# A change to a kernel

A Trainium2 kernel in Tile. Each change is traced through the code before it is run; then its result is given, and at the end why.

## The inputs

From the reference program:

~~~python
D_MODEL = 1024
BATCH = 1
SEQ = 256
DEPTH = 2
N_EVEN = (DEPTH + 1) // 2
N_ODD = DEPTH // 2
D_FF = 2816
RMS_EPS = 1e-6
MIX_WIDTH = D_MODEL
GMLP_WIDTH = MIX_WIDTH // 2
GMLP_GROUPS = 4
GMLP_GROUP_DIM = GMLP_WIDTH // GMLP_GROUPS
GMLP_CHUNK = 128
MOBA_WIDTH = MIX_WIDTH - GMLP_WIDTH
MOBA_HEAD_DIM = 128
MOBA_HEADS = MOBA_WIDTH // MOBA_HEAD_DIM
MOBA_BLOCK = 256
MOBA_TOPK = 3
MOBA_Q_CHUNK = 64
ROPE_THETA = 500000.0
ROT_DIM = MOBA_HEAD_DIM // 4
HYB_IN_WIDTH = 2 * GMLP_WIDTH + 3 * MOBA_WIDTH
CONV_WIDTH = 3
CONV_DIM = D_MODEL
NEG_INF = -1e30
kernel_name = 'hybrid_gmlp_moba_shortconv_macaron'
_drawn_inputs = setup_inputs
def setup_inputs(seed: int = 0) -> dict:
    key = jax.random.key(seed)
    ks = jax.random.split(key, 16)
    def nrm(k, shape, fan_in):
        return jax.random.normal(k, shape, jnp.float32) * (fan_in ** -0.5)
    def gain(k, shape):
        return 1.0 + 0.02 * jax.random.normal(k, shape, jnp.float32)
    return {
        'x': jax.random.normal(ks[0], (BATCH, SEQ, D_MODEL), jnp.float32),
        'positions': jnp.broadcast_to(jnp.arange(SEQ, dtype=jnp.int32)[None, :], (BATCH, SEQ)),
        'ffn_norm': gain(ks[1], (DEPTH, 2, D_MODEL)),
        'ffn_w_gate': nrm(ks[2], (DEPTH, 2, D_MODEL, D_FF), D_MODEL),
        'ffn_w_up': nrm(ks[3], (DEPTH, 2, D_MODEL, D_FF), D_MODEL),
        'ffn_w_down': nrm(ks[4], (DEPTH, 2, D_FF, D_MODEL), D_FF),
        'mix_norm': gain(ks[5], (DEPTH, D_MODEL)),
        'hyb_w_in': nrm(ks[6], (N_EVEN, D_MODEL, HYB_IN_WIDTH), D_MODEL),
        'gmlp_v_norm': gain(ks[7], (N_EVEN, GMLP_WIDTH)),
        'gmlp_w_s': nrm(ks[8], (N_EVEN, GMLP_GROUPS, GMLP_CHUNK, GMLP_CHUNK), GMLP_CHUNK),
        'gmlp_b_s': 1.0 + 0.1 * jax.random.normal(ks[9], (N_EVEN, GMLP_GROUPS, GMLP_CHUNK), jnp.float32),
        'hyb_w_out': nrm(ks[10], (N_EVEN, MIX_WIDTH, D_MODEL), MIX_WIDTH),
        'conv_w_in': nrm(ks[11], (N_ODD, D_MODEL, 3 * CONV_DIM), D_MODEL),
        'conv_w': nrm(ks[12], (N_ODD, CONV_WIDTH, CONV_DIM), CONV_WIDTH),
        'conv_w_out': nrm(ks[13], (N_ODD, CONV_DIM, D_MODEL), CONV_DIM),
        'final_norm': gain(ks[14], (D_MODEL,)),
    }
def setup_inputs(seed=0):
    import zlib
    import numpy as np
    out = dict(_drawn_inputs(seed))
    spreads = {}
    factors = {'ffn_norm': 2.903, 'gmlp_v_norm': 24.603, 'final_norm': 8.257, 'gmlp_b_s': 3.157}
    for name, (base, spread) in spreads.items():
        noise = np.random.default_rng([zlib.crc32(name.encode()), seed]).standard_normal(out[name].shape)
        drawn = base * np.exp(spread * noise) if base else spread * noise
        out[name] = jnp.asarray(drawn.astype(out[name].dtype))
    for name, factor in factors.items():
        out[name] = (out[name] * factor).astype(out[name].dtype)
    return out
~~~

## The kernel

This version passes the check below. Parts that the changes do not touch are left out, as marked.

~~~python
import math
from contextlib import ExitStack
import numpy as np
import concourse.bass as bass
import concourse.tile as tile
from concourse import mybir
from concourse._compat import with_exitstack
F32 = mybir.dt.float32
FR = mybir.dt.float32r
I32 = mybir.dt.int32
AF = mybir.ActivationFunctionType
ALU = mybir.AluOpType
AX = mybir.AxisListType
PSUM = bass.MemoryType.PSUM
P = 128
S = 256
NT = S // P
D = 1024
KB = D // P
FF = 2816
FB = FF // P
EPS = 1e-6
H = 4
HD = 128
HALF = 16
NEG = -1e30
RAW_BUFS = 5
HI_BUFS = 4
LO_BUFS = 4
AHEAD = 3
ORDER = "nnsnsnsnssnsnsnsnsnssnsssn"
class Item:
    def __init__(self, loads, split, sums=(), drop=None):
        self.loads, self.sums, self.split = loads, sums, split
        self.drop = [split] if drop is None else drop
class Weights:
    def __init__(self, nc, pool, items):
        self.nc, self.pool, self.items = nc, pool, items
        self.src = [load for item in items for load in item.loads]
        self.shapes = {name: tuple(src.shape) for name, src in self.src if src is not None}
        self.loaded = self.highs = self.lows = self.used = 0
        self.raw, self.parts, self.queue = {}, {}, []
        self.free = [f"raw{i}" for i in range(RAW_BUFS)]
    def load_piece(self, i, s, e):
        name, src = self.src[i]
        if name not in self.raw:
            tag = self.free.pop(0)
            shape = list(src.shape) if src is not None else [P, 4, 512]
            self.raw[name] = self.pool.tile(shape, F32, tag=tag, bufs=1, name="raw"), tag
            self.loaded = i + 1
        if src is not None:
            self.nc.sync.dma_start(self.raw[name][0][:, s:e], src[:, s:e])
    def load(self):
        while self.loaded < len(self.src) and self.free:
            src = self.src[self.loaded][1]
            self.load_piece(self.loaded, 0, 0 if src is None else src.shape[1])
    def tile(self, i):
        return self.raw[self.items[i].split][0]
    def part(self, i, tag):
        parts = self.parts.setdefault(i, {})
        if tag not in parts:
            parts[tag] = self.pool.tile(list(self.tile(i).shape), FR, tag=tag,
                                        bufs=HI_BUFS if tag == "whi" else LO_BUFS, name=f"{tag}{i}")
        return parts[tag]
    def sum(self, i):
        for dst, x, y, op in self.items[i].sums:
            self.nc.vector.tensor_tensor(self.raw[dst][0], self.raw[x][0], self.raw[y][0], op=op)
    def high(self, i, s, e):
        self.nc.scalar.activation(self.part(i, "whi")[:, s:e], self.tile(i)[:, s:e], AF.Copy)
        self.highs = i + 1
    def low(self, i, s, e):
        hi, lo, raw = self.part(i, "whi"), self.part(i, "wlo"), self.tile(i)
        self.nc.vector.tensor_tensor(lo[:, s:e], raw[:, s:e], hi[:, s:e].bitcast(F32), op=ALU.subtract)
        self.lows = i + 1
        if e == raw.shape[1]:
            for name in self.items[i].drop:
                self.free.append(self.raw.pop(name)[1])
            self.load()
    def afterwards(self, fn):
        self.queue.append(fn)
    def catch_up(self):
        n = min(len(self.items), self.used + AHEAD)
        while self.highs < n:
            self.sum(self.highs)
            self.high(self.highs, 0, self.tile(self.highs).shape[1])
        self.flush(min(len(self.items), self.used + AHEAD - 1))
    def flush(self, n=None):
        while self.lows < (self.highs if n is None else n):
            self.low(self.lows, 0, self.tile(self.lows).shape[1])
        queue, self.queue = self.queue, []
        for fn in queue:
            fn()
    def next(self, later=False):
        i = self.used
        self.used += 1
        if not later:
            self.catch_up()
        parts = self.parts.pop(i)
        return parts["whi"], parts["wlo"]
@with_exitstack
def block_kernel(ctx: ExitStack, tc: tile.TileContext, a, out):
    nc = tc.nc
    const = ctx.enter_context(tc.tile_pool(name="const", bufs=1))
    wpool = ctx.enter_context(tc.tile_pool(name="w", bufs=1))
    act = ctx.enter_context(tc.tile_pool(name="act", bufs=1))
    psum = ctx.enter_context(tc.tile_pool(name="psum", bufs=1, space=PSUM))
    ctx.enter_context(tc.manual_schedule())
    turns = {"ps": 0, "m": 0}
    def ps(i=None):
        if i is None:
            i = turns["ps"] = (turns["ps"] + 1) % 3
        return psum.tile([P, 2, 512], F32, tag=f"ps{i}", bufs=1, name="ps")
    def misc(i=None):
        if i is None:
            i = turns["m"] = (turns["m"] + 1) % 2
        return psum.tile([P, 512], F32, tag=f"m{i}", bufs=1, name="misc")
    def cols(w):
        return w.rearrange("(kb p) c -> p kb c", p=P)
    names = iter(range(1 << 20))
    def chunk(src):
        name = next(names)
        return Item([(name, src)], name)
    def plain_unit(g, u, c):
        for w in (g, u):
            for k in range(0, KB, 4):
                yield chunk(w[:, k:k + 4, c])
    def sum_unit(g, u, c):
        b11, b12, b21, b22, t = (next(names) for _ in range(5))
        lo, hi = slice(0, 4), slice(4, 8)
        yield Item([(b11, g[:, lo, c])], b11, drop=[])
        yield Item([(b12, u[:, lo, c]), (t, None)], t, [(t, b11, b12, ALU.subtract)])
        yield Item([(b22, u[:, hi, c])], b11, [(b12, b12, b22, ALU.add), (b11, b11, b12, ALU.subtract)], drop=[])
        yield Item([], b22)
        yield Item([], b12)
        yield Item([(b21, g[:, hi, c])], b21, drop=[])
        yield Item([], b11, [(b11, b11, b21, ALU.add)], drop=[b11, b21])
    def unit_cols(j):
        return slice(256 + j * 512, 256 + (j + 1) * 512)
    def ffn_items(l, s, natural):
# ... lines 140 to 142 left out
        plain = (i for j in (0, 2, 4) for i in plain_unit(g, u, unit_cols(j)))
        sums = (i for j in (1, 3) for i in sum_unit(g, u, unit_cols(j)))
        for c in ORDER:
            yield next(plain if c == "n" else sums)
        if natural:
            for c in range(2):
                for f in range(0, FB, 4):
                    yield chunk(d[:, f:min(f + 4, FB), c * 512:(c + 1) * 512])
        else:
            for dp in range(KB // 2):
                for f in range(0, FB, 8):
                    yield chunk(d[:, f:min(f + 8, FB), dp * 256:(dp + 1) * 256])
    def all_items():
        yield from ffn_items(0, 0, False)
        w = cols(a["hyb_w_in"][0])
        u = 0
        for c in (2, 3, 1, None, 4, None):
# ... lines 160 to 162 left out
            else:
                for k in range(0, KB, 4):
                    yield chunk(w[:, k:k + 4, c * 512:(c + 1) * 512])
        w = cols(a["hyb_w_out"][0])
# ... lines 167 to 178 left out
    W = Weights(nc, wpool, list(all_items()))
    ident = const.tile([P, P], F32, name="ident")
# ... lines 181 to 183 left out
    ones = const.tile([P, P], F32, name="ones")
    nc.vector.memset(ones, 1.0)
    causal = const.tile([P, NT * P], F32, name="causal")
# ... lines 187 to 189 left out
    warm = const.tile([P, 1], F32, name="warm")
    gains = {}
    def gain_rows(dma, sources):
        rows = act.tile([P, P], F32, tag="rows", bufs=2, name="rows")
# ... lines 194 to 198 left out
        def columns():
            m = misc(1)
            nc.tensor.transpose(m[:, :P], rows, ident)
            g = const.tile([P, r0], F32, name=f"gains_{sources[0][0]}")
            nc.vector.tensor_copy(g, m[:, :r0])
            c = 0
            for name, v in sources:
                gains[name] = g[:, c:c + v.shape[0]]
                c += v.shape[0]
        return columns
    def gain(name, i):
        return gains[name][:, i:i + 1]
    def mm_t(dst, w, x, start, stop):
        whi, wlo = w
        nc.tensor.matmul(dst, whi, x, start=start, stop=False, skip_group_check=True)
        nc.tensor.matmul(dst[:, :S], wlo, x[:, :S], start=False, stop=stop, skip_group_check=True)
    def mm_run(dst, ws, xs, start, stop):
        n = len(xs)
        for k in range(0, n, 2):
            for i in (k, k + 1):
                nc.tensor.matmul(dst, ws[i][0], xs[i], start=start and i == 0, stop=False, skip_group_check=True)
            for i in (k, k + 1):
                nc.tensor.matmul(dst[:, :S], ws[i][1], xs[i][:, :S], start=False, stop=stop and i == n - 1,
                                 skip_group_check=True)
    def mm_s(dst, w, x, start, stop):
        whi, wlo = w
        nc.tensor.matmul(dst[:, :S], whi, x[:, :S], start=start, stop=False, skip_group_check=True)
        nc.tensor.matmul(dst[:, :S], whi, x[:, S:], start=False, stop=False, skip_group_check=True)
        nc.tensor.matmul(dst[:, :S], wlo, x[:, :S], start=False, stop=stop, skip_group_check=True)
    def mm_n(dst, x, w, start, stop):
        (whi, wlo), (xhi, xlo) = w, x
        nc.tensor.matmul(dst, xhi, whi, start=start, stop=False, skip_group_check=True)
        nc.tensor.matmul(dst, xhi, wlo, start=False, stop=False, skip_group_check=True)
        nc.tensor.matmul(dst, xlo, whi, start=False, stop=stop, skip_group_check=True)
    def rsqrt(dst, src, scale, bias=EPS):
        n = src.shape[-1]
        def tmp(name, dtype=F32):
            return act.tile([P, n], dtype, tag=f"rs_{name}{n}", bufs=1, name=f"rs_{name}")
        v, h, q, z = tmp("v"), tmp("h", I32), tmp("q"), tmp("z")
        nc.vector.tensor_scalar(v, src, scale, bias, op0=ALU.mult, op1=ALU.add)
        nc.vector.tensor_scalar(h, v.bitcast(I32), 1, None, op0=ALU.logical_shift_right)
        nc.vector.tensor_scalar(h, h, -1.0, float(0x5F1FFFF9), op0=ALU.mult, op1=ALU.add)
        y = h.bitcast(F32)
        k = 0.375
        nc.vector.scalar_tensor_tensor(q, y, -0.703952253 * k, y, op0=ALU.mult, op1=ALU.mult)
        nc.vector.tensor_tensor(q, q, v, op=ALU.mult)
        nc.vector.scalar_tensor_tensor(z, q, 0.703952253 * 2.38924456 * k, y, op0=ALU.add, op1=ALU.mult)
        nc.vector.scalar_tensor_tensor(q, z, 1.0 / (k * k), z, op0=ALU.mult, op1=ALU.mult)
        nc.vector.tensor_tensor(q, q, v, op=ALU.mult)
        nc.vector.scalar_tensor_tensor(q, q, -10.0 / 3.0, q, op0=ALU.add, op1=ALU.mult)
        nc.vector.scalar_tensor_tensor(dst, q, 5.0, z, op0=ALU.add, op1=ALU.mult)
    def rsqrt_root(dst, src, scale, bias):
        v, q, y = (act.tile([P, 1], F32, tag=f"rr_{name}", bufs=1, name=f"rr_{name}") for name in "vqy")
        nc.scalar.activation(y, src, AF.Sqrt, scale=scale, bias=bias)
        nc.vector.tensor_scalar(v, src, scale, bias, op0=ALU.mult, op1=ALU.add)
        nc.vector.reciprocal(y, y)
        nc.vector.scalar_tensor_tensor(q, y, -0.5, y, op0=ALU.mult, op1=ALU.mult)
        nc.vector.tensor_tensor(q, q, v, op=ALU.mult)
        nc.vector.scalar_tensor_tensor(dst, q, 1.5, y, op0=ALU.add, op1=ALU.mult)
    def half(t, b):
        return t[:, b * S:(b + 1) * S]
    xT = [const.tile([P, 2 * S], F32, name=f"xT{c}") for c in range(KB // 2)]
    class Norm:
        def __init__(self, gain_of):
            self.gain_of = gain_of
            self.x = [None] * KB
            self.acc = act.tile([P, 2 * S], F32, tag="acc", bufs=1, name="acc")
            self.sums = self.rstd = self.rbc = None
        def parts(self, c, src):
            for b in range(2):
                d = 2 * c + b
                self.x[d] = act.tile([P, 2 * S], FR, tag=f"x{d}", name=f"x{d}")
                nc.scalar.activation(half(self.x[d], 0), half(src, b), AF.Copy, scale=self.gain_of(d))
            for b in range(2):
                d = 2 * c + b
                hi, lo = half(self.x[d], 0), half(self.x[d], 1)
                nc.vector.scalar_tensor_tensor(lo, half(src, b), self.gain_of(d), hi.bitcast(F32),
                                               op0=ALU.mult, op1=ALU.subtract)
        def squares(self, c):
            if c == 0:
                nc.scalar.activation(self.acc, xT[c], AF.Square)
            else:
                sq = act.tile([P, 2 * S], F32, tag="sq", bufs=1, name="sq")
                nc.scalar.activation(sq, xT[c], AF.Square)
                nc.vector.tensor_tensor(self.acc, self.acc, sq, op=ALU.add)
            if c == KB // 2 - 1:
                self.sums = act.tile([P, S], F32, tag="sums", bufs=1, name="sums")
                nc.vector.tensor_tensor(self.sums, half(self.acc, 0), half(self.acc, 1), op=ALU.add)
        def column(self):
            m = misc()
            for t in range(NT):
                nc.tensor.matmul(m[:, t:t + 1], self.sums[:, t * P:(t + 1) * P], ones[:, :1], start=True, stop=True)
            self.rstd = act.tile([P, NT], F32, tag="rstd", bufs=1, name="rstd")
            rsqrt(self.rstd, m[:, :NT], 1.0 / D)
        def broadcast(self):
            diag = act.tile([P, NT, P], F32, tag="diag", bufs=1, name="diag")
            for t in range(NT):
                nc.vector.tensor_scalar(diag[:, t], ident, self.rstd[:, t:t + 1], None, op0=ALU.mult)
            m = misc()
            nc.tensor.matmul(m[:, :S], ones, diag.rearrange("p t i -> p (t i)"), start=True, stop=True)
            self.rbc = act.tile([P, 1, S], F32, tag="rbc", bufs=1, name="rbc")
            nc.scalar.activation(self.rbc[:, 0], m[:, :S], AF.Copy)
            self.rbc2 = self.rbc.to_broadcast([P, 2, S])
    def residual(norm, y, scale):
        for c in y:
            for b in range(2):
                nc.vector.scalar_tensor_tensor(pair(xT[c]), y[c][:, :, b * S:(b + 1) * S], scale, pair(xT[c]),
                                               op0=ALU.mult, op1=ALU.add)
        for c in y:
            norm.parts(c, xT[c])
    def pair(t):
        return t.rearrange("p (b s) -> p b s", b=2)
    def big(name, dtype=F32):
        return act.tile([P, 2, 512], dtype, tag="h", bufs=11, name=name)
    def split(src, j, late=False):
        x = big(f"hx{j}", FR)
        hi, lo = x[:, :, :S], x[:, :, S:]
        nc.scalar.activation(hi, pair(src), AF.Copy)
        def low():
            nc.vector.tensor_tensor(lo, pair(src), hi.bitcast(F32), op=ALU.subtract)
        if late:
            W.afterwards(low)
        else:
            low()
        return [x[:, b] for b in range(2)]
    def copied(p, tag):
        r = act.tile([P, 2 * S], F32, tag=tag, bufs=2, name=tag)
        nc.scalar.activation(pair(r), p, AF.Copy)
        return r
    def added(p, tag):
        r = copied(p[:, :, S:], tag)
        nc.vector.tensor_tensor(pair(r), pair(r), p[:, :, :S], op=ALU.add)
        return r
    def by_token(x, row, tag):
        r = x if len(x.shape) == 2 else act.tile([P, 2 * S], F32, tag=tag, bufs=2, name=tag)
        nc.vector.tensor_tensor(pair(r), pair(x) if len(x.shape) == 2 else x, row.to_broadcast([P, 2, S]),
                                op=ALU.mult)
        return r
    def wcol(w, k, c):
        return w[0][:, k, c * P:(c + 1) * P], w[1][:, k, c * P:(c + 1) * P]
    def t_step(tiles, k, x, start, stop, mm=mm_t):
        for w, p in tiles:
            for b in range(2):
                mm(p[:, b], wcol(w, k, b), x, start, stop)
    def open_pairs(xs, order=range(KB), mm=mm_t):
        tiles = [(W.next(later=i > 0), ps()) for i in range(2)]
        W.flush(W.used + 1)
        order = list(order)
        for k in order:
            t_step(tiles, k, xs[k], k == order[0], k == order[-1], mm)
        return [p for _, p in tiles]
    def t_pair(xs, mid=None, mm=None):
        w, p = W.next(), ps()
        for b in range(2):
            if b and mid is not None:
                mid()
            if mm is None:
                mm_run(p[:, b], [wcol(w, k, b) for k in range(len(xs))], xs, True, True)
                continue
            for k in range(len(xs)):
                mm(p[:, b], wcol(w, k, b), xs[k], k == 0, k == len(xs) - 1)
        return p
    def out_projection(h, norm, order):
        ys = open_pairs(h, order)
        W.catch_up()
        residual(norm, dict(enumerate(ys)), 1.0)
        done = range(2)
        for c in range(2, KB // 2):
            y = t_pair(h)
            for d in done:
                norm.squares(d)
            residual(norm, {c: y}, 1.0)
            done = [c]
        norm.squares(c)
    class Sums:
        def __init__(self, norm):
            self.norm, self.parts = norm, []
        def gained(self):
            self.xg = [big(f"xg{k}").rearrange("p a (b s) -> p (a b) s", b=2) for k in range(2)]
            for d in range(KB):
                nc.scalar.activation(self.xg[d // 4][:, d % 4], half(xT[d // 2], d % 2), AF.Copy,
                                     scale=self.norm.gain_of(d))
            self.tmp = [big(f"xs{i}") for i in range(2)]
        def x(self, t, k):
            return self.xg[k][:, :, t * P:(t + 1) * P]
        def make(self, i):
            f = [self.tmp[j // 2][:, j % 2].rearrange("p (b i) -> p b i", b=4) for j in range(4)]
            if i == 0:
                nc.vector.tensor_tensor(f[0], self.x(1, 1), self.x(1, 0), op=ALU.subtract)
            elif i == 1:
                nc.vector.scalar_tensor_tensor(f[1], f[0], -1.0, self.x(0, 0), op0=ALU.mult, op1=ALU.subtract)
            elif i == 2:
                nc.vector.tensor_tensor(f[2], self.x(0, 1), f[1], op=ALU.add)
            else:
                nc.vector.tensor_tensor(f[3], self.x(1, 0), self.x(0, 0), op=ALU.subtract)
            r = big(f"xp{i}", FR)
            src = self.tmp[i // 2][:, i % 2]
            nc.scalar.activation(r[:, 0], src, AF.Copy)
            nc.vector.tensor_tensor(r[:, 1], src, r[:, 0].bitcast(F32), op=ALU.subtract)
            self.parts.append([[r[:, j, k * P:(k + 1) * P] for j in range(2)] for k in range(4)])
    room = {}
    def ffn(norm, nxt, hooks=None, opened=None):
        h = [None] * FB
        later = []
        def run_later():
            fn = later.pop(0) if later else None
            if fn is not None:
                fn()
        def gated(g, u):
            s, v = (by_token(x, norm.rbc, tag) for x, tag in ((g, "ev_g"), (u, "ev_u")))
            nc.scalar.activation(s, s, AF.Silu)
            nc.vector.tensor_tensor(v, s, v, op=ALU.mult)
            h[:2] = split(v, 0, True)
        def turned(v, f):
            def turn(q):
                m = misc(1)
                for b in range(2):
                    for t in range(NT):
                        o = (2 * q + b) * P
                        nc.tensor.transpose(m[:, b * S + t * P:b * S + (t + 1) * P], v[t][:, o:o + P], ident)
                h[f + 2 * q:f + 2 * q + 2] = split(m, f + 2 * q)
            later.extend([None, lambda: turn(0), None, lambda: turn(1)])
        def x_at(t, d):
            return tuple(half(norm.x[d], j)[:, t * P:(t + 1) * P] for j in range(2))
        def times(u, t, dst, src):
            nc.vector.scalar_tensor_tensor(dst, u, norm.rstd[:, t:t + 1], src, op0=ALU.mult, op1=ALU.mult)
        def silu(dst, g, t):
            nc.scalar.activation(dst, g, AF.Silu, scale=norm.rstd[:, t:t + 1])
        def plain(f):
            s = []
            for j in range(2):
                p = ps(1 + j)
                for i in range(2):
                    w = W.next()
                    for kk in range(4):
                        for t in range(NT):
                            mm_n(p[:, t], x_at(t, 4 * i + kk), (w[0][:, kk], w[1][:, kk]), i + kk == 0, i + kk == 4)
                    if i and j == 0:
                        for t in range(NT):
                            s.append(act.tile([P, 512], F32, tag="ev_g", bufs=2, name="s"))
                            silu(s[t], p[:, t], t)
                    if i and j == 1:
                        v = [act.tile([P, 512], F32, tag="ev_u", bufs=2, name="v") for t in range(NT)]
                        for t in range(NT):
                            times(p[:, t], t, v[t], s[t])
                        turned(v, f)
                    yield
        def summed(f):
            p, b = ps(0), misc(0)
            a, c = p[:, 0], p[:, 1]
            if "sums" not in room:
                room["sums"] = act.tile([P, 4, 512], F32, tag="xn", bufs=1, name="r")
            p1, q15, q16, s0 = (room["sums"][:, i] for i in range(4))
            def product(dst, x, first, last):
                w = W.next()
                for kk in range(4):
                    mm_n(dst, x(kk), (w[0][:, kk], w[1][:, kk]), first and kk == 0, last and kk == 3)
            def add(dst, x, y):
                nc.vector.tensor_tensor(dst, x, y, op=ALU.add)
            product(a, lambda k: x_at(0, k), True, True)
            nc.scalar.activation(p1, a, AF.Copy)
            yield
            product(c, lambda k: xs.parts[0][k], True, True)
            add(q15, p1, c)
            yield
            product(b, lambda k: xs.parts[1][k], True, True)
            add(q16, p1, b)
            yield
            product(c, lambda k: xs.parts[2][k], False, True)
            add(q16, q16, c)
            yield
            product(b, lambda k: xs.parts[3][k], False, True)
            add(q15, q15, b)
            yield
            product(a, lambda k: x_at(0, 4 + k), False, True)
            silu(s0, a, 0)
            times(q16, 0, q16, s0)
            yield
            product(b, lambda k: x_at(1, 4 + k), False, True)
            add(p1, p1, b)
            silu(p1, p1, 1)
            times(q15, 1, q15, p1)
            turned([q16, q15], f)
            yield
        ps_pairs = opened or open_pairs(norm.x)
        norm.column()
        g0, u0 = (added(p, tag) for p, tag in zip(ps_pairs, ("ev_g", "ev_u")))
        W.catch_up()
        xs = Sums(norm)
        steps = {"n": (i for j in (0, 2, 4) for i in plain(2 + 4 * j)),
                 "s": (i for j in (1, 3) for i in summed(2 + 4 * j))}
        def first():
            norm.broadcast()
            gated(g0, u0)
            xs.gained()
        head = {0: first, 1: lambda: xs.make(0), 3: lambda: xs.make(1), 5: lambda: xs.make(2), 6: lambda: xs.make(3)}
        for i, kind in enumerate(ORDER):
            next(steps[kind])
            run_later()
            if i in head:
                head[i]()
            if hooks and i in hooks:
                hooks[i]()
        later[:] = [fn for fn in later if fn is not None]
        if nxt is None:
            return h, run_later
        for c in range(KB // 2):
            y = ps()
            for f0 in range(0, FB, 8):
                w = W.next()
                for b in range(2):
                    run_later()
                    n = min(8, FB - f0)
                    mm_run(y[:, b], [wcol(w, i, b) for i in range(n)], h[f0:f0 + n], f0 == 0, f0 + n == FB)
            residual(nxt, {c: y}, 0.5)
# ... lines 514 to 516 left out
    def load_small():
        small["turn"] = gain_rows(nc.sync, [
            ("mix", a["mix_norm"].rearrange("l (b p) -> (l b) p", p=P)),
            ("vn", a["gmlp_v_norm"].rearrange("l (b p) -> (l b) p", p=P)),
            ("cw", a["conv_w"].rearrange("l i (b p) -> (l i b) p", p=P))])
        pos = small["pos"] = const.tile([P, NT], I32, name="pos_i")
        nc.sync.dma_start(pos, a["positions"][0].rearrange("(t p) -> p t", p=P))
        invf = small["invf"] = const.tile([P, HALF], F32, name="invf")
        nc.sync.dma_start(invf, bass.AP(tensor=a["inv_freq"].tensor, offset=a["inv_freq"].offset,
                                        ap=[[0, P], [1, HALF]]))
        w_s = small["w"] = act.tile([P, H, P], F32, tag="sq", bufs=1, name="w_s")
        nc.sync.dma_start(w_s, a["gmlp_w_s"][0].rearrange("g t s -> t g s"))
        b_bc = small["b"] = act.tile([P, H, P], F32, tag="z", bufs=2, name="b_bc")
        nc.sync.dma_start(b_bc, bass.AP(tensor=a["gmlp_b_s"].tensor, offset=a["gmlp_b_s"].offset,
                                        ap=[[0, P], [P, H], [1, P]]))
        nc.gpsimd.affine_select(out=w_s, in_=w_s, compare_op=ALU.is_ge, fill=0.0, base=0,
                                pattern=[[0, H], [-1, P]], channel_multiplier=1)
    def v3(x):
        return x.rearrange("p (t i) -> p t i", t=NT)
    def angles():
        n = NT * HALF
        def tmp(name):
            return const.tile([P, n], F32, name=name)
        posf = const.tile([P, NT, 1], F32, name="posf")
# ... lines 541 to 562 left out
    def sines():
        ang, ng = small["ang"]
        sn, cs = (const.tile([P, NT * HALF], F32, name=name) for name in ("sin1", "cos1"))
        nc.scalar.activation(sn, ang, AF.Sin)
        nc.scalar.activation(cs, ng, AF.Sin)
        small["sc"] = sn, cs
    def tables():
        sn, cs = small["sc"]
        cc = const.tile([P, NT, 1, 2, HALF], F32, name="cos2")
        ss = const.tile([P, NT, 1, 2, HALF], F32, name="sin2")
        for j in range(2):
            nc.vector.tensor_copy(cc[:, :, 0, j], v3(cs))
        nc.vector.tensor_scalar(ss[:, :, 0, 0], v3(sn), -1.0, None, op0=ALU.mult)
        nc.vector.tensor_copy(ss[:, :, 0, 1], v3(sn))
        small["rot"] = cc, ss
    def turn_small():
        small["turn"]()
        wp = misc(1)
        for g in range(H):
            nc.tensor.transpose(wp[:, g * P:(g + 1) * P], small["w"][:, g], ident)
        w_t = small["wt"] = act.tile([P, H, P], F32, tag="z", bufs=2, name="w_t")
        nc.scalar.activation(w_t.rearrange("p g t -> p (g t)"), wp, AF.Copy)
    turn = gain_rows(nc.scalar, [("ffn", a["ffn_norm"].rearrange("l s (b p) -> (l s b) p", p=P))])
    nc.scalar.activation(warm, ones[:, :1], AF.Silu)
    xin = act.tile([P, NT, D], F32, tag="xn", bufs=1, name="xin")
    x_src = a["x"][0].rearrange("(t p) d -> p t d", p=P)
    def load_x(c):
        nc.sync.dma_start(xin[:, :, c * S:(c + 1) * S], x_src[:, :, c * S:(c + 1) * S])
# ... lines 591 to 601 left out
    norm = Norm(lambda d: gain("ffn", d))
    turned = []
    def turn_x(c, p):
        for b in range(2):
            for t in range(NT):
                nc.tensor.transpose(p[:, b * S + t * P:b * S + (t + 1) * P],
                                    xin[:, t, (2 * c + b) * P:(2 * c + b + 1) * P], ident)
        turned.append(p)
    def prepare(c):
        s, e = 2 * c, 2 * c + 2
        W.high(0, s, e)
        W.low(0, s, e)
        norm.parts(c, turned[c])
        W.high(1, s, e)
        W.low(1, s, e)
# ... lines 617 to 619 left out
    opened = [(tuple(W.part(i, tag) for tag in ("whi", "wlo")), ps()) for i in range(2)]
# ... lines 621 to 629 left out
        W.next(later=True)
# ... lines 631 to 639 left out
    def start_hybrid():
        sines()
        turn_small()
    nxt = Norm(lambda d: gain("mix", d))
    ffn(norm, nxt, {8: load_small, 15: angles, 20: start_hybrid, 21: tables}, [p for _, p in opened])
    norm = nxt
    def project(mid=None):
        p = ps()
        for c in range(2):
            w = W.next()
            for kk in range(4):
                k = 4 * c + kk
                for t in range(NT):
                    mm_n(p[:, t], tuple(half(norm.x[k], j)[:, t * P:(t + 1) * P] for j in range(2)),
                         (w[0][:, kk], w[1][:, kk]), k == 0, k == KB - 1)
            if c == 0 and mid is not None:
                mid()
        return p
    def scaled(p, name, func=AF.Copy):
        r = big(name)
        for t in range(NT):
            nc.scalar.activation(r[:, t], p[:, t], func, scale=norm.rstd[:, t:t + 1])
        return [r[:, t] for t in range(NT)]
    def rotary(xs):
        cc, ss = small["rot"]
        for t, x in enumerate(xs):
            v = x.rearrange("p (h e) -> p h e", h=H)
            rot = v[:, :, :2 * HALF].rearrange("p h (j i) -> p h j i", j=2)
            ta = act.tile([P, H, 2, HALF], F32, tag="rot_a", bufs=2, name="rot_a")
            tb = act.tile([P, H, 2, HALF], F32, tag="rot_b", bufs=2, name="rot_b")
            nc.vector.tensor_tensor(ta, rot, cc[:, t].to_broadcast([P, H, 2, HALF]), op=ALU.mult)
            for j in range(2):
                nc.vector.tensor_tensor(tb[:, :, j], rot[:, :, 1 - j], ss[:, t, :, j].to_broadcast([P, H, HALF]),
                                        op=ALU.mult)
            nc.vector.tensor_tensor(rot, ta, tb, op=ALU.add)
    def heads_t(xs, name):
        r, p = big(name), ps()
        for t, x in enumerate(xs):
            for h in range(H):
                nc.tensor.transpose(p[:, t, h * P:(h + 1) * P], x[:, h * P:(h + 1) * P], ident)
        for t in range(NT):
            nc.scalar.activation(r[:, t], p[:, t], AF.Copy)
        return [r[:, t] for t in range(NT)]
# ... lines 683 to 685 left out
    def take_q():
        state["q"] = scaled(q_ps, "q")
        rotary(state["q"])
    k_ps = project(take_q)
    norm.broadcast()
    def take_k():
        state["k"] = scaled(k_ps, "k")
        rotary(state["k"])
        state["qt"] = heads_t(state["q"], "qT")
# ... lines 695 to 697 left out
    ssq = act.tile([P, NT], F32, tag="ssq", name="ssq")
    for t in range(NT):
        junk = act.tile([P, 512], F32, tag="ev_g", bufs=2, name="junk")
# ... lines 701 to 703 left out
    def scores():
        s0p, s1p = misc(), ps()
        pr0, pr1 = big("prob0"), big("prob1")
        for h in range(H):
            hs = slice(h * P, (h + 1) * P)
            nc.tensor.matmul(s0p[:, hs], q_t[0][:, hs], k_t[0][:, hs], start=True, stop=True)
        for h in range(H):
            hs = slice(h * P, (h + 1) * P)
            for t in range(NT):
                o = (h % 2) * S + t * P
                nc.tensor.matmul(s1p[:, h // 2, o:o + P], q_t[1][:, hs], k_t[t][:, hs], start=True, stop=True)
        for pr, sp, t, n in ((pr0[:, 0], s0p, 0, 4), (pr1[:, 0], s1p[:, 0], 1, 2), (pr1[:, 1], s1p[:, 1], 1, 2)):
            keys = (t + 1) * P
# ... lines 717 to 719 left out
            mx = act.tile([P, H], F32, tag="mx", bufs=3, name="mx")
            sm = act.tile([P, H], F32, tag="sm", bufs=3, name="sm")
# ... lines 722 to 727 left out
        r2 = act.tile([P, NT], F32, tag="vrstd", name="vrstd")
        rsqrt(r2, ssq, 1.0 / 512)
        for t in range(NT):
            nc.vector.tensor_scalar(vg[t], vg[t], r2[:, t:t + 1], None, op0=ALU.mult)
    def normalize():
        for t, n, pr, sm in groups:
            nc.vector.reciprocal(sm[:, :n], sm[:, :n])
            nc.vector.tensor_tensor(pr, pr, sm[:, :n, None].to_broadcast([P, n, (t + 1) * P]), op=ALU.mult)
    def gate(p):
        u = by_token(added(p, "ev_u"), norm.rbc, "ev_u")
        nc.scalar.activation(u, u, AF.Gelu_apprx_tanh)
        return u
    def gated(c, u):
        nc.vector.tensor_tensor(mixed[c], mixed[c], u, op=ALU.mult)
        return split(mixed[c], f"c{c}")
    u_ps = t_pair(norm.x, scores)
    u0 = gate(u_ps)
    normalize()
    v_ps = project()
    v_sb = scaled(v_ps, "v")
    pt_ab, pt_c = big("pt_ab"), big("pt_c")
    pt_a = [pt_ab[:, c].rearrange("p (h k) -> p h k", h=2) for c in range(2)]
    pt_b = pt_c[:, 0].rearrange("p (h k) -> p h k", h=H)
    p = misc()
    for h in range(H):
        nc.tensor.transpose(p[:, h * P:(h + 1) * P], groups[0][2][:, h], ident)
    for c in range(2):
        nc.vector.tensor_copy(pt_a[c][:, :, :P], p[:, c * S:(c + 1) * S].rearrange("p (h k) -> p h k", h=2))
    p = ps()
    for c in range(2):
        for kt in range(NT):
            for h in range(2):
                o = (2 * kt + h) * P
                nc.tensor.transpose(p[:, c, o:o + P], groups[1 + c][2][:, h, kt * P:(kt + 1) * P], ident)
    for c in range(2):
        nc.scalar.activation(pt_a[c][:, :, P:], p[:, c, :S].rearrange("p (h k) -> p h k", h=2), AF.Copy)
        nc.scalar.activation(pt_b[:, 2 * c:2 * c + 2], p[:, c, S:].rearrange("p (h k) -> p h k", h=2), AF.Copy)
    mixed = []
    def mix():
        ms, m_ps = big("mixed"), ps()
        for c in range(2):
            p = m_ps[:, c]
            for b in range(2):
                g = 2 * c + b
                for n in range(NT):
                    o = b * S + n * P
                    nc.tensor.matmul(p[:, o:o + P], vg[n][:, g * P:(g + 1) * P], small["wt"][:, g],
                                     start=True, stop=True)
        for c in range(2):
            p, m = m_ps[:, c], ms[:, c]
# ... lines 778 to 784 left out
    def attend():
        o_ps = [misc(), misc()]
        for c in range(2):
            p = o_ps[c]
            for b in range(2):
                h = 2 * c + b
                hs = slice(h * P, (h + 1) * P)
                nc.tensor.matmul(half(p, b), v_sb[0][:, hs], pt_a[c][:, b], start=True, stop=False)
                nc.tensor.matmul(p[:, b * S + P:(b + 1) * S], v_sb[1][:, hs], pt_b[:, h], start=False, stop=True)
        for c in range(2):
            heads.extend(split(o_ps[c], f"c{c + 2}"))
    u_ps = t_pair(norm.x, mix)
    cat = gated(0, u0)
    attend()
    cat += gated(1, gate(u_ps)) + heads
    nxt = Norm(lambda d: gain("ffn", KB + d))
    out_projection(cat, nxt, (0, 1, 4, 5, 6, 7, 2, 3))
    norm = nxt
    nxt = Norm(lambda d: gain("ffn", 2 * KB + d))
    ffn(norm, nxt)
    norm = nxt
    nxt = Norm(lambda d: gain("mix", KB + d))
    ffn(norm, nxt)
    norm = nxt
    conv = []
    def convolve(c, cp, xp, r2):
        z = act.tile([P, 2, S + 2], F32, tag="z", bufs=2, name="z")
        nc.vector.memset(z[:, :, 0:2], 0.0)
        y = by_token(cp, r2, "ev_g")
        nc.vector.tensor_tensor(z[:, :, 2:], xp, pair(y), op=ALU.mult)
        for b in range(2):
            d = 2 * c + b
            nc.scalar.activation(half(y, b), z[:, b, 2:], AF.Copy, scale=gain("cw", 2 * KB + d))
        for i in (1, 0):
            for b in range(2):
                d = 2 * c + b
                nc.vector.scalar_tensor_tensor(half(y, b), z[:, b, i:i + S], gain("cw", i * KB + d), half(y, b),
                                               op0=ALU.mult, op1=ALU.add)
        nc.vector.tensor_tensor(pair(y), pair(y), norm.rbc2, op=ALU.mult)
        return y
    def conv_pair():
        return t_pair(norm.x, mm=mm_s)[:, :, :S]
    first = []
    for p, tag in zip(open_pairs(norm.x, mm=mm_s), ("ev_g", "ev_u")):
        first.append(copied(p[:, :, :S], tag))
    norm.column()
    W.catch_up()
    cp, xp = first[0], pair(first[1])
    bp = pair(copied(conv_pair(), "ev_u"))
    W.flush()
    norm.broadcast()
    r2bc = act.tile([P, S], F32, tag=f"rs_v{S}", bufs=1, name="r2bc")[:, None, :]
    nc.vector.tensor_tensor(r2bc, norm.rbc, norm.rbc, op=ALU.mult)
    for c in range(KB // 2):
        if c == 0:
            cn = copied(conv_pair(), "ev_g")
            W.flush()
            y = convolve(c, cp, xp, r2bc)
        nc.vector.tensor_tensor(pair(y), bp, pair(y), op=ALU.mult)
        conv += split(y, f"v{c}")
        if c < KB // 2 - 1:
            cp, xp = cn if c == 0 else conv_pair(), conv_pair()
            y = convolve(c + 1, cp, xp, r2bc)
            bp = conv_pair()
    nxt = Norm(lambda d: gain("ffn", 3 * KB + d))
    out_projection(conv, nxt, range(KB))
    norm = nxt
    g_bc = [act.tile([P, 512], F32, tag="z", bufs=2, name=f"g_bc{c}") for c in range(2)]
    def load_final():
        for c in range(2):
            nc.sync.dma_start(g_bc[c], bass.AP(tensor=a["final_norm"].tensor,
                                               offset=a["final_norm"].offset + c * 512, ap=[[0, P], [1, 512]]))
    def back():
        for c in range(2):
            p2 = ps()
            for t in range(NT):
                p = p2[:, t]
                for j in range(4):
                    src = xT[2 * c + j // 2][:, (j % 2) * S + t * P:(j % 2) * S + (t + 1) * P]
                    nc.tensor.transpose(p[:, j * P:(j + 1) * P], src, ident)
            for t in range(NT):
                p = p2[:, t]
                nc.vector.tensor_copy(xn[:, t, c * 512:(c + 1) * 512], p)
    h, run_later = ffn(norm, None, {8: load_final})
    xn = act.tile([P, NT, D], F32, tag="xn", bufs=1, name="xn")
    back()
    def down(y, w, f0, fs, t, lo, hi):
        ts_ = slice(t * P, (t + 1) * P)
        for f in fs:
            mm_n(y, tuple(half(h[f], j)[:, ts_] for j in range(2)), (w[0][:, f - f0, lo:hi], w[1][:, f - f0, lo:hi]),
                 f == 0, f == FB - 1)
    def finish(y, t, lo, hi, part):
        o = xn[:, t, lo:hi]
        nc.vector.scalar_tensor_tensor(o, y, 0.5, o, op0=ALU.mult, op1=ALU.add)
        junk = act.tile([P, 512], F32, tag="ev_g", bufs=2, name="junk")
        nc.scalar.activation(junk[:, :hi - lo], o, AF.Square, accum_out=part)
    def gained(t, lo, hi):
        nc.vector.tensor_tensor(xn[:, t, lo:hi], xn[:, t, lo:hi], g_bc[lo // 512][:, lo % 512:(hi - 1) % 512 + 1], op=ALU.mult)
    sums = [act.tile([P, 4], F32, tag="ssq_f", bufs=2, name=f"ssq_f{t}") for t in range(NT)]
    base = [act.tile([P, 1], F32, tag="base", bufs=2, name=f"base{t}") for t in range(NT)]
    rf = [act.tile([P, 1], F32, tag="rfin", bufs=2, name=f"rfin{t}") for t in range(NT)]
    blocks = [range(f, min(f + 4, FB)) for f in range(0, FB, 4)]
    p0, p1 = ps(), ps()
    y0 = [p0[:, t] for t in range(NT)]
    for fs in blocks:
        w = W.next()
        for t in range(NT):
            run_later()
            down(y0[t], w, fs[0], fs, t, 0, 512)
    y1 = [[(p1[:, 0], 512, 1024)], [(misc(), 512, 768), (misc(), 768, 1024)]]
    for fs in blocks[:3]:
        w = W.next()
        if fs[0] == 0:
            for t in range(NT):
                finish(y0[t], t, 0, 512, sums[t][:, 0:1])
                nc.vector.tensor_scalar(base[t], sums[t][:, 0:1], 1.0 / D, EPS, op0=ALU.mult, op1=ALU.add)
                gained(t, 0, 512)
        for t in range(NT):
            for y, lo, hi in y1[t]:
                down(y[:, :hi - lo], w, fs[0], fs, t, lo - 512, hi - 512)
    last = [(fs, W.next()) for fs in blocks[3:]]
    for t in range(NT):
        for j, (y, lo, hi) in enumerate(y1[t]):
            y = y[:, :hi - lo]
            for fs, w in last:
                down(y, w, fs[0], fs, t, lo - 512, hi - 512)
            finish(y, t, lo, hi, sums[t][:, 1 + j:2 + j])
            if hi < D:
                nc.vector.scalar_tensor_tensor(base[t], sums[t][:, 1 + j:2 + j], 1.0 / D, base[t],
                                               op0=ALU.mult, op1=ALU.add)
                gained(t, lo, hi)
            else:
                rsqrt_root(rf[t], sums[t][:, 1 + j:2 + j], 1.0 / D, base[t])
                o = act.tile([P, 512], F32, tag=("sq", "acc")[t], bufs=1, name="out_a")
                nc.scalar.activation(o, xn[:, t, :512], AF.Copy, scale=rf[t])
                nc.sync.dma_start(out[0, t * P:(t + 1) * P, :512], o)
                o = act.tile([P, 512], F32, tag="ev_u", bufs=2, name="out_b")
# ... lines 922 to 926 left out
_INS = ["x", "positions", "ffn_norm", "ffn_w_gate", "ffn_w_up", "ffn_w_down", "mix_norm", "hyb_w_in", "gmlp_v_norm",
        "gmlp_w_s", "gmlp_b_s", "hyb_w_out", "conv_w_in", "conv_w", "conv_w_out", "final_norm"]
def kernel(**inputs):
# ... lines 930 to 933 left out
    def give(name, v):
        arrays[f"in_{name}"] = v
        args[name] = nc.dram_tensor(f"in_{name}", v.shape, mybir.dt.from_np(v.dtype), kind="ExternalInput").ap()
# ... lines 937 to 939 left out
    out = nc.dram_tensor("out", (1, S, D), F32, kind="ExternalOutput").ap()
# ... lines 941 to 945 left out
~~~

## The check

Each version is built for the chip and then run in the instruction-level simulator with its race detector on. The run must end, and the outputs must be finite and agree with the reference within bounds. A version can fail by a data race, a semaphore race, a deadlock, NaN or inf, wrong values, a read of memory that it has not written, or a refusal by the build. The simulator fills memory that was never written with NaN and refuses most reads of bytes that still belong to an earlier tile. Tile gives a tile its slot at its first write; tiles of one tag take their slots in the order in which the code first writes them, while other ready work may be reordered; a deadlock over slots is found when the kernel is built.

## Change 1, to the kernel above

~~~diff
--- before.py
+++ after.py
@@ -38,7 +38,7 @@
         self.nc, self.pool, self.items = nc, pool, items
         self.src = [load for item in items for load in item.loads]
         self.shapes = {name: tuple(src.shape) for name, src in self.src if src is not None}
-        self.loaded = self.highs = self.lows = self.used = 0
+        self.loaded = self.summed = self.highs = self.lows = self.used = 0
         self.raw, self.parts, self.queue = {}, {}, []
         self.free = [f"raw{i}" for i in range(RAW_BUFS)]
     def load_piece(self, i, s, e):
@@ -62,9 +62,11 @@
             parts[tag] = self.pool.tile(list(self.tile(i).shape), FR, tag=tag,
                                         bufs=HI_BUFS if tag == "whi" else LO_BUFS, name=f"{tag}{i}")
         return parts[tag]
-    def sum(self, i):
-        for dst, x, y, op in self.items[i].sums:
-            self.nc.vector.tensor_tensor(self.raw[dst][0], self.raw[x][0], self.raw[y][0], op=op)
+    def sums(self, n):
+        while self.summed < min(len(self.items), n):
+            for dst, x, y, op in self.items[self.summed].sums:
+                self.nc.vector.tensor_tensor(self.raw[dst][0], self.raw[x][0], self.raw[y][0], op=op)
+            self.summed += 1
     def high(self, i, s, e):
         self.nc.scalar.activation(self.part(i, "whi")[:, s:e], self.tile(i)[:, s:e], AF.Copy)
         self.highs = i + 1
@@ -81,9 +83,10 @@
     def catch_up(self):
         n = min(len(self.items), self.used + AHEAD)
         while self.highs < n:
-            self.sum(self.highs)
+            self.sums(self.highs + 1)
             self.high(self.highs, 0, self.tile(self.highs).shape[1])
         self.flush(min(len(self.items), self.used + AHEAD - 1))
+        self.sums(self.used + AHEAD + 1)
     def flush(self, n=None):
         while self.lows < (self.highs if n is None else n):
             self.low(self.lows, 0, self.tile(self.lows).shape[1])
@@ -121,8 +124,8 @@
         name = next(names)
         return Item([(name, src)], name)
     def plain_unit(g, u, c):
-        for w in (g, u):
-            for k in range(0, KB, 4):
+        for k in range(0, KB, 4):
+            for w in (g, u):
                 yield chunk(w[:, k:k + 4, c])
     def sum_unit(g, u, c):
         b11, b12, b21, b22, t = (next(names) for _ in range(5))
@@ -290,12 +293,12 @@
                 nc.tensor.matmul(m[:, t:t + 1], self.sums[:, t * P:(t + 1) * P], ones[:, :1], start=True, stop=True)
             self.rstd = act.tile([P, NT], F32, tag="rstd", bufs=1, name="rstd")
             rsqrt(self.rstd, m[:, :NT], 1.0 / D)
+            self.diag = act.tile([P, NT, P], F32, tag="diag", bufs=1, name="diag")
+            for t in range(NT):
+                nc.vector.tensor_scalar(self.diag[:, t], ident, self.rstd[:, t:t + 1], None, op0=ALU.mult)
         def broadcast(self):
-            diag = act.tile([P, NT, P], F32, tag="diag", bufs=1, name="diag")
-            for t in range(NT):
-                nc.vector.tensor_scalar(diag[:, t], ident, self.rstd[:, t:t + 1], None, op0=ALU.mult)
             m = misc()
-            nc.tensor.matmul(m[:, :S], ones, diag.rearrange("p t i -> p (t i)"), start=True, stop=True)
+            nc.tensor.matmul(m[:, :S], ones, self.diag.rearrange("p t i -> p (t i)"), start=True, stop=True)
             self.rbc = act.tile([P, 1, S], F32, tag="rbc", bufs=1, name="rbc")
             nc.scalar.activation(self.rbc[:, 0], m[:, :S], AF.Copy)
             self.rbc2 = self.rbc.to_broadcast([P, 2, S])
@@ -409,7 +412,7 @@
             nc.scalar.activation(s, s, AF.Silu)
             nc.vector.tensor_tensor(v, s, v, op=ALU.mult)
             h[:2] = split(v, 0, True)
-        def turned(v, f):
+        def turned(v, f, n):
             def turn(q):
                 m = misc(1)
                 for b in range(2):
@@ -417,7 +420,7 @@
                         o = (2 * q + b) * P
                         nc.tensor.transpose(m[:, b * S + t * P:b * S + (t + 1) * P], v[t][:, o:o + P], ident)
                 h[f + 2 * q:f + 2 * q + 2] = split(m, f + 2 * q)
-            later.extend([None, lambda: turn(0), None, lambda: turn(1)])
+            later.extend([None] * n + [lambda: turn(0)] + [None] * (2 - n) + [lambda: turn(1)])
         def x_at(t, d):
             return tuple(half(norm.x[d], j)[:, t * P:(t + 1) * P] for j in range(2))
         def times(u, t, dst, src):
@@ -425,23 +428,24 @@
         def silu(dst, g, t):
             nc.scalar.activation(dst, g, AF.Silu, scale=norm.rstd[:, t:t + 1])
         def plain(f):
-            s = []
-            for j in range(2):
-                p = ps(1 + j)
-                for i in range(2):
+            p, s = [None, None], []
+            for i in range(2):
+                for j in range(2):
                     w = W.next()
+                    if i == 0:
+                        p[j] = ps(1 + j)
                     for kk in range(4):
                         for t in range(NT):
-                            mm_n(p[:, t], x_at(t, 4 * i + kk), (w[0][:, kk], w[1][:, kk]), i + kk == 0, i + kk == 4)
+                            mm_n(p[j][:, t], x_at(t, 4 * i + kk), (w[0][:, kk], w[1][:, kk]), i + kk == 0, i + kk == 4)
                     if i and j == 0:
                         for t in range(NT):
                             s.append(act.tile([P, 512], F32, tag="ev_g", bufs=2, name="s"))
-                            silu(s[t], p[:, t], t)
+                            silu(s[t], p[0][:, t], t)
                     if i and j == 1:
                         v = [act.tile([P, 512], F32, tag="ev_u", bufs=2, name="v") for t in range(NT)]
                         for t in range(NT):
-                            times(p[:, t], t, v[t], s[t])
-                        turned(v, f)
+                            times(p[1][:, t], t, v[t], s[t])
+                        turned(v, f, 1)
                     yield
         def summed(f):
             p, b = ps(0), misc(0)
@@ -478,10 +482,9 @@
             add(p1, p1, b)
             silu(p1, p1, 1)
             times(q15, 1, q15, p1)
-            turned([q16, q15], f)
+            turned([q16, q15], f, 2)
             yield
         ps_pairs = opened or open_pairs(norm.x)
-        norm.column()
         g0, u0 = (added(p, tag) for p, tag in zip(ps_pairs, ("ev_g", "ev_u")))
         W.catch_up()
         xs = Sums(norm)
@@ -491,7 +494,8 @@
             norm.broadcast()
             gated(g0, u0)
             xs.gained()
-        head = {0: first, 1: lambda: xs.make(0), 3: lambda: xs.make(1), 5: lambda: xs.make(2), 6: lambda: xs.make(3)}
+        head = {0: norm.column, 1: first, 2: lambda: xs.make(0), 3: lambda: xs.make(1), 5: lambda: xs.make(2),
+                6: lambda: xs.make(3)}
         for i, kind in enumerate(ORDER):
             next(steps[kind])
             run_later()
@@ -734,13 +738,14 @@
             nc.vector.reciprocal(sm[:, :n], sm[:, :n])
             nc.vector.tensor_tensor(pr, pr, sm[:, :n, None].to_broadcast([P, n, (t + 1) * P]), op=ALU.mult)
     def gate(p):
-        u = by_token(added(p, "ev_u"), norm.rbc, "ev_u")
+        u = act.tile([P, 2 * S], F32, tag="ev_u", bufs=2, name="u")
+        nc.vector.tensor_tensor(pair(u), p[:, :, :S], norm.rbc2, op=ALU.mult)
         nc.scalar.activation(u, u, AF.Gelu_apprx_tanh)
         return u
     def gated(c, u):
         nc.vector.tensor_tensor(mixed[c], mixed[c], u, op=ALU.mult)
         return split(mixed[c], f"c{c}")
-    u_ps = t_pair(norm.x, scores)
+    u_ps = t_pair(norm.x, scores, mm_s)
     u0 = gate(u_ps)
     normalize()
     v_ps = project()
@@ -793,7 +798,7 @@
                 nc.tensor.matmul(p[:, b * S + P:(b + 1) * S], v_sb[1][:, hs], pt_b[:, h], start=False, stop=True)
         for c in range(2):
             heads.extend(split(o_ps[c], f"c{c + 2}"))
-    u_ps = t_pair(norm.x, mix)
+    u_ps = t_pair(norm.x, mix, mm_s)
     cat = gated(0, u0)
     attend()
     cat += gated(1, gate(u_ps)) + heads
@@ -827,17 +832,17 @@
     first = []
     for p, tag in zip(open_pairs(norm.x, mm=mm_s), ("ev_g", "ev_u")):
         first.append(copied(p[:, :, :S], tag))
-    norm.column()
     W.catch_up()
     cp, xp = first[0], pair(first[1])
     bp = pair(copied(conv_pair(), "ev_u"))
+    norm.column()
     W.flush()
+    cn = copied(conv_pair(), "ev_g")
     norm.broadcast()
     r2bc = act.tile([P, S], F32, tag=f"rs_v{S}", bufs=1, name="r2bc")[:, None, :]
     nc.vector.tensor_tensor(r2bc, norm.rbc, norm.rbc, op=ALU.mult)
     for c in range(KB // 2):
         if c == 0:
-            cn = copied(conv_pair(), "ev_g")
             W.flush()
             y = convolve(c, cp, xp, r2bc)
         nc.vector.tensor_tensor(pair(y), bp, pair(y), op=ALU.mult)
@@ -867,7 +872,6 @@
                 nc.vector.tensor_copy(xn[:, t, c * 512:(c + 1) * 512], p)
     h, run_later = ffn(norm, None, {8: load_final})
     xn = act.tile([P, NT, D], F32, tag="xn", bufs=1, name="xn")
-    back()
     def down(y, w, f0, fs, t, lo, hi):
         ts_ = slice(t * P, (t + 1) * P)
         for f in fs:
@@ -891,6 +895,8 @@
         for t in range(NT):
             run_later()
             down(y0[t], w, fs[0], fs, t, 0, 512)
+        if fs[0] == 8:
+            back()
     y1 = [[(p1[:, 0], 512, 1024)], [(misc(), 512, 768), (misc(), 768, 1024)]]
     for fs in blocks[:3]:
         w = W.next()
~~~

### Trace

1. The hunks in order.
 - `Weights`: counter `summed`; `sum(i)` becomes `sums(n)`, called per high and once at the end of `catch_up`, one item further ahead. Touches raw tiles.
 - `plain_unit`: item order becomes g lo, u lo, g hi, u hi.
 - `Norm`: `diag` moves from `broadcast` to `column`, kept as `self.diag`.
 - `turned` takes `n`, which sets the spacing of `later`.
 - `plain`: loops swapped, tiles `ps(1)` and `ps(2)` both open.
 - `ffn`: `norm.column` moves to head 0, `first` to 1, `make(0)` to 2.
 - `gate` multiplies PSUM by `rbc2`; both `t_pair` calls use `mm_s`.
 - Conv: `norm.column()` comes later, `cn` earlier.
 - Tail: `back()` moves from before `p0, p1 = ps(), ps()` into the first block loop, after `fs[0] == 8`. Tags ps0 to ps2.

2. Sums ahead. Could an early sum overwrite a raw tile whose low part is unread? With `used` = u, highs cover items to u+2, lows to u+1, sums to u+3. Sum-unit item 2 writes `b11` and `b12`. When it is item u+3, item 1 is at most u+2 and item 0 at most u+1, so item 0's low has read `b11`; item 1 splits `t`. Item 6 writes `b11`, while item 5, perhaps not yet lowered, splits `b21`, which is only read. The `summed` counter runs each item once.

3. Are the raw slots there? At item 1 with its neighbour: `b11`, `b12`, `t` and one plain chunk, four of `RAW_BUFS = 5`. For item 2: `b11`, `b12`, `b22`, one plain chunk, and `t` if its low is outstanding, at most five. In `ORDER` the first unit's items 0, 1, 2 sit at 2, 4, 6 and the second's at 15, 17, 19, with plain chunks between, so `t` is gone by then. Fits.

4. `plain`. Weight order g lo, u lo, g hi, u hi against i outer, j inner: trip 0 is (i=0, j=0) into ps1, trip 1 (0,1) into ps2, trip 2 (1,0) finishes g and runs silu, trip 3 (1,1) finishes u. Start is `i + kk == 0`, and stop is `i + kk == 4`, true at i=1, kk=3 but not at i=0 (kk is at most 3). Each `p[j][:, t]` is its own 2 KiB bank, so the group left open while the other tile runs loses no written bits; the Trainium skill's PSUM page says a first-matmul clear covers only the bank holding its output. Holds.

5. Heads. Is `rstd` read before it is written? `column` runs after step 0; the first `silu` in `plain` is at ORDER index 3. `first` at 1 reads `self.diag`, written by `column`. `xs.parts[0]` is made at 2 and read at index 4; parts 1, 2, 3 are made at 3, 5, 6 and read at 6, 8, 9. `misc()` in heads 0 and 1 precedes `misc(0)` in `summed`, whose first step is index 2 and whose first write of `b` is index 6. Ordered.

6. `gate` and `mm_s`. `mm_s` puts hi·hi, hi·lo and lo·hi into `dst[:, :S]`, and `gate` reads `p[:, :, :S]` only, so no unwritten column is read. The vector instruction has one PSUM input and `rbc2` in SBUF, legal under the skill's one-PSUM-input limit. `rbc2` is set by `norm.broadcast()` after `k_ps`, earlier. `mm` also has `mid` honoured before the second half. Fine.

7. Conv. `first` holds one `ev_g` and one `ev_u`; `bp` takes the second `ev_u`, `cn` the second `ev_g`; `by_token` on a 2-D tile works in place. `column` still precedes `broadcast`. Two buffers per tag suffice.

8. `later` at the end of the last ffn. Index 24 extends `[None, None, t0, t1]`, index 25 `[None, t0, None, t1]`; one pop each leaves four turns after filtering. The loop `for fs in blocks` calls `run_later()` twice per trip, so all four turns run by f0 = 4, before `back()`. So `room["sums"]` on tag `xn` has had its last read when `back()` first writes `xn`. And the h entries for f 14 to 21 exist before use at f0 = 12 and later. That tag is safe.

9. `back()` and the ps ring. Which tags does it take in its new place? `ps()` advances `turns["ps"]` modulo 3; the explicit `ps(0)`, `ps(1 + j)` calls leave it alone. Call the value k. `p0, p1 = ps(), ps()` take k+1 and k+2. Trips f0 = 0, 4, 8 write `p0`: `down(y0[t], ...)` with start at f = 0 and stop only at f = 21. Then `back()`: c = 0 takes k+3 = k, the third tag. c = 1 takes k+4 = k+1 modulo 3, the tag of `p0`, with `bufs=1`.

10. Is `p0` finished there? No: trips f0 = 12, 16, 20 still accumulate into `y0`, and `finish(y0[t], ...)` reads it in the next loop. The slot goes at first write; the first write of `p2` for c = 1 is `nc.tensor.transpose(p[:, j * P:...], src, ident)`. It needs the release of `p0`, which depends on every accessor of `p0`, the matmuls of f0 = 12 to 20 and the vector reads included.

11. Could those go first? The context is `tc.manual_schedule()`, and the matmuls stand behind the transposes on the tensor engine's queue; the skill's TensorE page says matmuls start and complete in program order, with only weight loads pulled ahead. So the transpose waits for `p0`'s release and that release waits for matmuls behind the transpose. In the earlier placement `back()` took k+1 and k+2, `p0` k, `p1` k+1, each predecessor having been read out before, so no cycle existed. Here nothing in the printed lines breaks it: only three tags exist and `p0` is live.

12. Left out partly: all_items, ffn_items, mix, scores, and lines 922 to 926. None touches the ps ring between `p0` and `back()`.

13. Weighing. The sums, plain order, heads, gate and conv hold on the traced lines. The moved `back()` asks for the slot of the open accumulator `p0` on every schedule, since the ring position is fixed modulo 3. The forecast is a cycle over a PSUM slot, found when the kernel is built, before any value is computed.

Verdict before the run: it deadlocks (chance of passing: 4 in 100).

### Result

The version deadlocked.

~~~text
DeadlockException: Deadlock detected!
Tile raw_7096 (needed by I-7097, InstDMACopy from kernel.py::52) is waiting for a slot of tag 'raw4' of pool 'w' (bufs=1); all of that tag's slots are held by raw_6888.
Tile ps_7081 (needed by I-7082, InstMatmult from kernel.py::869) is waiting for a slot of tag 'ps2' of pool 'psum' (bufs=1); all of that tag's slots are held by ps_6946.
Tile whi185_7122 (needed by I-7123, InstActivation from kernel.py::71) is waiting for a slot of tag 'whi' of pool 'w' (bufs=4); all of that tag's slots are held by whi181_6948, whi182_6994, whi183_7040, whi184_7092.
If the tiles on a line above must be live at the same time, raise bufs= for their tag or give some of them another tag.
  line 947, in kernel: with tile.TileContext(nc) as tc:
~~~

## Trying a fix

Steps 9 to 11 found it: `ps_7081`, the second `p2` of `back()`, waits at line 869 for `ps2`, held by the open `p0`, `ps_6946`. The `raw4` and `whi` lines likely follow. `back()` can take the third tag for both trips, which keeps its new place.

~~~diff
--- before.py
+++ after.py
@@ -862,5 +862,5 @@
     def back():
         for c in range(2):
-            p2 = ps()
+            p2 = ps((turns["ps"] + 1) % 3)
             for t in range(NT):
                 p = p2[:, t]
~~~

After `p0, p1 = ps(), ps()` the counter stays put, so both trips name the one tag that neither `p0` nor `p1` takes, here `ps1`. The second `p2` waits only for the first one's two copies, which precede it in the code. Those copies need `xn`, whose earlier readers ran by f0 = 4. The residual risk is a wrong value elsewhere in change 1 that the build failure hid; the traced sums, heads and convolution look ordered. Chance of passing: 90 in 100.

The patched version passed the check.

The run confirms that the slot cycle is gone and that no second fault shows in this check; the patched version was not run on a chip. The patch cures the fault and keeps `back()` inside the loop. It gives up an overlap: both trips share one tag, so the second trip's transposes wait for the first trip's copies. No run tested the other hunks of change 1 alone.

## Why change 1 failed

A new tile of a one-buffer PSUM tag cannot have its first write, while the tag's earlier tile is open, in work queued ahead of that tile's remaining matmuls and reads. The rule comes from `bufs=1` and the order that `tc.manual_schedule()` keeps; the turn modulo 3 is what put the second `p2` on the tag of `p0`, and the message bears it out. Before the change, `back()` asked for its last `ps` tile before `p0` was opened, so every request for a `ps` tag found its predecessor's uses earlier in the code.

On a chip. The build stops while the instructions are being ordered, so no program exists and nothing reaches a chip.

The trace in hindsight. The forecast was right. Steps 9 to 11 decided it, and they hold. Recounted: 26 `ORDER` steps, with the sum units' first three items at 2, 4, 6 and 15, 17, 19; four turns left after filtering; six blocks of at most four, with stop at f = 21. Step 12 sets aside left-out lines, harmlessly, since the collision holds for every k. The failing build computed no values. The patched version keeps the edits of steps 2 to 8, so its pass settles those doubts as far as the check goes. The trace named no second fault, and the run showed none.

To carry over. When a block that takes tiles from a rotating set of one-buffer PSUM tags is moved into an open accumulation, count the turns from the accumulator's tile and check that no moved tile on its tag is first written before its last matmul and read.
